# A change to a kernel

A Trainium2 kernel in Tile for eight cores. Each change is traced through the code before it is run; then its result is given, and at the end why.

## The inputs

From the reference program:

~~~python
D_MODEL = 2048
BATCH = 1
SEQ = 512
DEPTH = 1
CHUNK = 64
N_MIXERS = 4
CONV_KERNEL = 31
LN_EPS = 1e-5
RWKV_HEAD_DIM = 64
RWKV_HEADS = D_MODEL // RWKV_HEAD_DIM
DECAY_LORA = 96
AAA_LORA = 96
GATE_LORA = 256
GN_EPS = 64e-5
SHORT_KERNEL = 3
FOX_HEAD_DIM = 128
FOX_HEADS = D_MODEL // FOX_HEAD_DIM
Q_BLOCK = 128
D_FF = 4 * D_MODEL
RMS_EPS = 1e-6
kernel_name = "hybrid_conformer_rwkv7_shortconv_fox_trunk"
~~~

The reference program's inputs, by name, type and shape, before any split over the cores:

~~~text
x: bfloat16 [1, 512, 2048]
norm1_g: bfloat16 [1, 2048]
norm2_g: bfloat16 [1, 2048]
mlp_w1: bfloat16 [1, 2048, 8192]
mlp_w2: bfloat16 [1, 8192, 2048]
cc_w_in: bfloat16 [1, 2048, 4096]
cc_b_in: bfloat16 [1, 4096]
cc_dw: bfloat16 [1, 31, 2048]
cc_dw_b: bfloat16 [1, 2048]
cc_ln_g: bfloat16 [1, 2048]
cc_ln_b: bfloat16 [1, 2048]
cc_w_out: bfloat16 [1, 2048, 2048]
cc_b_out: bfloat16 [1, 2048]
rw_mu: bfloat16 [0, 6, 2048]
rw_w_rkv: bfloat16 [0, 3, 2048, 2048]
rw_w0: bfloat16 [0, 2048]
rw_w1: bfloat16 [0, 2048, 96]
rw_w2: bfloat16 [0, 96, 2048]
rw_a0: bfloat16 [0, 2048]
rw_a1: bfloat16 [0, 2048, 96]
rw_a2: bfloat16 [0, 96, 2048]
rw_g1: bfloat16 [0, 2048, 256]
rw_g2: bfloat16 [0, 256, 2048]
rw_k_k: bfloat16 [0, 2048]
rw_k_a: bfloat16 [0, 2048]
rw_r_k: bfloat16 [0, 32, 64]
rw_gn_g: bfloat16 [0, 2048]
rw_gn_b: bfloat16 [0, 2048]
rw_w_o: bfloat16 [0, 2048, 2048]
sc_w_in: bfloat16 [0, 2048, 6144]
sc_conv_w: bfloat16 [0, 3, 2048]
sc_w_out: bfloat16 [0, 2048, 2048]
fx_w_qkvf: bfloat16 [0, 2048, 6160]
fx_b_f: bfloat16 [0, 16]
fx_w_o: bfloat16 [0, 2048, 2048]
final_g: bfloat16 [2048]
~~~

## The kernel

This version passes the check below.

~~~python
from contextlib import ExitStack
import concourse.bass as bass
from concourse import mybir
BF = mybir.dt.bfloat16
F32 = mybir.dt.float32
ACT = mybir.ActivationFunctionType
ALU = mybir.AluOpType
AX = mybir.AxisListType
ALL = [list(range(8))]
M8 = ("core_a", "core_b", "hbm")
D = 2048
T = 512
KT = 16
KB = 1024
def input_shard_spec():
    return {
        "mlp_w1": (None, None, M8),
        "mlp_w2": (None, None, M8),
        "cc_w_out": (None, None, M8),
        "cc_dw": (None, None, M8),
        "cc_dw_b": (None, M8),
        "cc_ln_g": (None, M8),
        "cc_ln_b": (None, M8),
        "cc_b_out": (None, M8),
        "norm2_g": (None, M8),
        "final_g": (M8,),
    }
def kernel(tc, ins, outs):
    nc = tc.nc
    out = outs[0][0]
    pid = nc.sync.partition_id()
    with ExitStack() as ctx:
        sb = lambda name, bufs=1: ctx.enter_context(tc.sbuf_pool(name=name, bufs=bufs))
        big, ov, w1p, wp, hp, cp, sp = (sb(n) for n in ("big", "ov", "w1p", "wp", "hp", "cp", "sp"))
        pacc = ptp = ctx.enter_context(tc.psum_pool(name="pacc", bufs=6))
        pms = ctx.enter_context(tc.psum_pool(name="pms", bufs=2))
        xs = [big.tile([128, 2, D], BF, name=f"xs{h}", offset=8 * KB * h) for h in range(2)]
        xT = [big.tile([128, KT, 256], BF, name=f"xT{h}", offset=(16 + 8 * h) * KB) for h in range(2)]
        win = [big.tile([128, 4, 512], BF, name=f"win{c}", offset=(32 + 4 * c) * KB) for c in range(4)]
        ust = big.tile([128, 8, 32 + T], BF, name="ust", offset=48 * KB)
        wb = big.tile([128, 64, 32], BF, name="wb", offset=48 * KB + 8704)
        u = big.tile([128, 2, 4 + T], BF, name="u", offset=48 * KB + 12800)
        ctx.enter_context(tc.manual_schedule())
        x = ins["x"][0]
        w_in = ins["cc_w_in"][0].rearrange("(kt p) (i c) -> p kt i c", p=128, i=2)
        pbg = cp.tile([16, 128], BF, name="pbg")
        pb = cp.tile([14, 128], BF, name="pb")
        dwr = cp.tile([31, 256], BF, name="dwr")
        b_in = ins["cc_b_in"][0].rearrange("(i c) -> i c", i=2)
        xd = x.rearrange("(h t p) c -> h p t c", h=2, p=128)
        def load_x(h, i):
            nc.sync.dma_start(out=xs[h][:, :, 1024 * i:1024 * i + 1024], in_=xd[h, :, :, 1024 * i:1024 * i + 1024])
        def load_win(c):
            for i in range(2):
                nc.sync.dma_start(out=win[c][:, :, 256 * i:256 * i + 256], in_=w_in[:, 4 * c:4 * c + 4, i, bass.ds(pid * 256, 256)])
        load_x(0, 0)
        nc.scalar.dma_start(out=pbg[:], in_=ins["norm1_g"][0].rearrange("(k p) -> k p", p=128))
        load_x(0, 1)
        nc.scalar.dma_start(out=dwr[:], in_=ins["cc_dw"][0])
        for c in range(4):
            load_win(c)
        load_x(1, 0)
        load_x(1, 1)
        for i in range(2):
            nc.sync.dma_start(out=pb[10 + 2 * i:12 + 2 * i, :], in_=b_in[i, bass.ds(pid * 256, 256)].rearrange("(k p) -> k p", p=128))
        xo = wp.tile([128, 4, 256], BF, name="xo")
        nc.sync.dma_start(out=xo[:], in_=x[:, bass.ds(pid * 256, 256)].rearrange("(t p) c -> p t c", p=128))
        wout = wp.tile([128, KT, 256], BF, name="wout")
        wod = ins["cc_w_out"][0].rearrange("(kt p) c -> p kt c", p=128)
        for i in range(2):
            nc.sync.dma_start(out=wout[:, 8 * i:8 * i + 8, :], in_=wod[:, 8 * i:8 * i + 8, :])
        w1 = [w1p.tile([128, KT, 256], BF, name=f"w1_{i}", offset=8 * KB * i) for i in range(4)]
        w1d = ins["mlp_w1"][0].rearrange("(kt p) c -> p kt c", p=128)
        w2 = [big.tile([128, 8, 256], BF, name=f"w2_{m}", offset=4 * KB * m) for m in range(8)]
        w2d = ins["mlp_w2"][0].rearrange("(r m p) c -> p r m c", m=8, p=128)
        def load_w1(i, k, gate=True):
            if gate:
                nc.gpsimd.memset(w1[i][0:1, 8 * k, 0:2], 0.0)
            nc.sync.dma_start(out=w1[i][:, 8 * k:8 * k + 8, :], in_=w1d[:, 8 * k:8 * k + 8, 256 * i:256 * i + 256])
        def load_w2(m):
            nc.gpsimd.memset(w2[m][0:1, 0, 0:2], 0.0)
            nc.sync.dma_start(out=w2[m][:], in_=w2d[:, :, m, :])
        gF = cp.tile([128, 256], BF, name="gF")
        warm = cp.tile([128, 1], F32, name="warm")
        nc.vector.memset(warm[:], 0.0)
        nc.scalar.activation(warm[:], warm[:], ACT.Silu)
        ident = cp.tile([128, 128], BF, name="ident")
        identf = cp.tile([128, 128], F32, name="identf")
        for t_ in (ident, identf):
            nc.gpsimd.memset(t_[:], 0.0)
            nc.gpsimd.affine_select(out=t_[:], in_=t_[:], compare_op=ALU.not_equal, fill=1.0, base=0, pattern=[[-1, 128]], channel_multiplier=1)
        mhalf = cp.tile([128, 2], F32, name="mhalf")
        nc.gpsimd.memset(mhalf[:], -0.5)
        rev = cp.tile([31, 32], BF, name="rev")
        nc.gpsimd.memset(rev[:], 0.0)
        nc.gpsimd.affine_select(out=rev[:], in_=rev[:], compare_op=ALU.not_equal, fill=0.5, base=-30, pattern=[[1, 32]], channel_multiplier=1)
        ones = cp.tile([128, 1], BF, name="ones")
        onesf = cp.tile([128, 128], F32, name="onesf")
        nc.gpsimd.memset(ones[:], 1.0)
        nc.gpsimd.memset(onesf[:], 1.0)
        nc.gpsimd.memset(u[:, :, 0:4], 0.0)
        nc.gpsimd.memset(ust[:, :, 0:32], 0.0)
        for i, n in enumerate(["cc_dw_b", "cc_ln_g", "cc_ln_b", "cc_b_out", "norm2_g"]):
            nc.gpsimd.dma_start(out=pb[2 * i:2 * i + 2, :], in_=ins[n][0].rearrange("(k p) -> k p", p=128))
        wps = pms.tile([128, 128], F32, tag="ms", name="wps")
        for i in range(26):
            nc.tensor.matmul(wps[:], lhsT=ident[:], rhs=ident[:], start=True, stop=True)
        gps = pms.tile([128, 16], BF, tag="ms", name="gps")
        nc.tensor.transpose(gps[:], pbg[:], ident[0:16, 0:16])
        parg = cp.tile([128, 16], F32, name="parg")
        nc.vector.tensor_copy(parg[:], gps[:])
        par = cp.tile([128, 14], F32, name="par")
        hbg = cp.tile([128, 2], F32, name="hbg")
        def params():
            pps = pms.tile([128, 14], BF, tag="ms", name="pps")
            nc.tensor.transpose(pps[:], pb[:], ident[0:14, 0:14])
            nc.vector.tensor_copy(par[:], pps[:])
            nc.vector.tensor_scalar(hbg[:], par[:, 12:14], 0.5, None, ALU.mult)
        col = lambda b: (lambda m: par[:, b + m:b + m + 1])
        g1 = lambda kt: parg[:, kt:kt + 1]
        dwb, lng, lnb, bo, g2, bv = col(0), col(2), col(4), col(6), col(8), col(10)
        wc = cp.tile([128, 64], BF, name="wc")
        mask = cp.tile([128, 32], BF, name="mask")
        def taps():
            wcp = pms.tile([128, 8, 8], F32, tag="ms", name="wcp")
            for g in range(8):
                for j in range(4):
                    nc.tensor.matmul(wcp[32 * j:32 * j + 32, g, :], lhsT=dwr[:, 32 * g:32 * g + 32], rhs=rev[:, j::4], start=True, stop=True, tile_position=(0, 32 * j))
            nc.vector.tensor_copy(wc[:], wcp[:].rearrange("p g b -> p (g b)"))
        def block_taps():
            nc.vector.tensor_reduce(out=mask[:], in_=ident[:].rearrange("p (j c) -> p c j", j=4), axis=AX.X, op=ALU.max)
            nc.gpsimd.tensor_tensor(wb[:], wc[:].unsqueeze(2).to_broadcast([128, 64, 32]), mask[:].unsqueeze(1).to_broadcast([128, 64, 32]), ALU.mult)
        ssq = cp.tile([128, 4, 2], F32, name="ssq")
        rstd1 = cp.tile([128, 4], F32, name="rstd1")
        rB = cp.tile([128, T], F32, name="rB")
        def tr_mm(h, c):
            tp = ptp.tile([128, 4, 256], BF, tag="bank", name="tp")
            for k in range(4):
                for t in range(2):
                    nc.tensor.transpose(tp[:, k, t * 128:(t + 1) * 128], xs[h][:, t, (4 * c + k) * 128:(4 * c + k + 1) * 128], ident[:])
            return tp
        def tr_evac(h, c, tp):
            for k in range(4):
                kt = 4 * c + k
                if c % 2 == 0:
                    nc.vector.tensor_scalar(xT[h][:, kt, :], tp[:, k, :], g1(kt), None, ALU.mult)
                else:
                    nc.scalar.activation(xT[h][:, kt, :], tp[:, k, :], ACT.Copy, scale=g1(kt))
        def sumsq_s(h, t, i):
            junk = sp.tile([128, 1024], BF, tag="junk", name="junk")
            nc.scalar.activation(junk[:], xs[h][:, t, 1024 * i:1024 * i + 1024], ACT.Square, accum_out=ssq[:, 2 * h + t, i:i + 1])
        def sumsq_v(h, t, i):
            xv = xs[h][:, t, 1024 * i:1024 * i + 1024]
            junk2 = sp.tile([128, 1024], BF, tag="junk2", name="junk2")
            nc.vector.scalar_tensor_tensor(junk2[:], xv, 1.0, xv, ALU.mult, ALU.mult, accum_out=ssq[:, 2 * h + t, i:i + 1])
        def rstd(h):
            s1 = sp.tile([128, 2], F32, tag="s1", name="s1", bufs=2)
            nc.vector.tensor_reduce(out=s1[:], in_=ssq[:, 2 * h:2 * h + 2, :], axis=AX.X, op=ALU.add)
            nc.vector.tensor_scalar(s1[:], s1[:], 1.0 / D, 1e-6, ALU.mult, ALU.add)
            nc.gpsimd.tensor_tensor(rstd1[:, 2 * h:2 * h + 2], s1[:], mhalf[:], ALU.pow)
        def rstd_rows(h):
            dg = sp.tile([128, 2, 128], F32, tag="dg", name="dg")
            rp = pms.tile([128, 256], F32, tag="ms", name="rp")
            for t in range(2):
                nc.vector.tensor_scalar(dg[:, t, :], identf[:], rstd1[:, 2 * h + t:2 * h + t + 1], None, ALU.mult)
                nc.tensor.matmul(rp[:, t * 128:(t + 1) * 128], lhsT=onesf[:], rhs=dg[:, t, :], start=True, stop=True)
            nc.scalar.copy(rB[:, 256 * h:256 * h + 256], rp[:])
        def glu_pre(h, m, pv, pg):
            r = rB[:, 256 * h:256 * h + 256]
            tg = sp.tile([128, 256], F32, tag="tg", name="tg", bufs=2)
            nc.vector.tensor_tensor(tg[:], pg, r, ALU.mult)
            tv = sp.tile([128, 256], F32, tag="tv", name="tv", bufs=2)
            nc.vector.tensor_tensor(tv[:], pv, r, ALU.mult)
            th = sp.tile([128, 256], F32, tag="th", name="th", bufs=2)
            nc.scalar.activation(th[:], tg[:], ACT.Tanh, bias=hbg[:, m:m + 1], scale=0.5)
            tb = sp.tile([128, 256], F32, tag="tb", name="tb", bufs=2)
            nc.scalar.activation(tb[:], tv[:], ACT.Identity, bias=bv(m))
            return th, tb
        def glu_post(h, m, th, tb):
            nc.vector.scalar_tensor_tensor(u[:, m, 4 + 256 * h:260 + 256 * h], th[:], 1.0, tb[:], ALU.add, ALU.mult)
        def s1_mm(h, m, vg, kt, ps):
            nc.tensor.matmul(ps[:], lhsT=win[kt // 4][:, kt % 4, vg * 256 + m * 128:vg * 256 + (m + 1) * 128], rhs=xT[h][:, kt, :], start=kt == 0, stop=kt == KT - 1)
        def conv_sel(h, m, gb):
            t0 = 256 * h
            sel = ptp.tile([128, 2, 256], F32, tag="bank", name="sel")
            for gg in range(2):
                gi = 2 * gb + gg
                for j in range(4):
                    nc.tensor.matmul(sel[32 * j:32 * j + 32, gg, :], lhsT=ident[:, 32 * gi:32 * gi + 32], rhs=u[:, m, 4 + t0 - j:260 + t0 - j], start=True, stop=True, tile_position=(0, 32 * j))
            return sel
        def conv_sel_evac(h, m, gb, eng, sel):
            t0 = 256 * h
            g0 = 4 * m + 2 * gb
            dst = ust[:, g0:g0 + 2, 32 + t0:288 + t0]
            if eng == "v":
                nc.vector.tensor_copy(dst, sel[:])
            else:
                nc.scalar.copy(dst, sel[:])
        def conv_taps(h, m):
            t0 = 256 * h
            cv = pacc.tile([128, 256], F32, tag="bank", name="cv")
            for b in range(8):
                for gi in range(4):
                    g = 4 * m + gi
                    nc.tensor.matmul(cv[32 * gi:32 * gi + 32, :], lhsT=wb[:, 8 * g + b, :], rhs=ust[:, g, 32 + t0 - 4 * b:288 + t0 - 4 * b], start=b == 0, stop=b == 7, tile_position=(0, 32 * gi))
            return cv
        def conv_evac(m, cv, u2, u2s):
            nc.vector.tensor_scalar(u2[:, m, :], cv[:], dwb(m), None, ALU.add)
            nc.scalar.activation(u2s[:, m, :], cv[:], ACT.Square, bias=dwb(m))
        def conv_stats(h, u2, u2s):
            st = pms.tile([128, 4], F32, tag="ms", name="st")
            for i, src in enumerate((u2, u2s)):
                for t in range(2):
                    for m in range(2):
                        nc.tensor.matmul(st[:, 2 * i + t:2 * i + t + 1], lhsT=src[:, m, t * 128:(t + 1) * 128], rhs=ones[:], start=m == 0, stop=m == 1)
            stm = cp.tile([128, 4], F32, name=f"stm{h}")
            nc.vector.tensor_copy(stm[:], st[:])
            return stm
        def ln_rstd(sta):
            tot = sp.tile([128, 4], F32, tag="tot", name="tot", bufs=2)
            nc.vector.tensor_reduce(out=tot[:], in_=sta[:].rearrange("p r t -> p t r"), axis=AX.X, op=ALU.add)
            mr = sp.tile([128, 4], F32, tag="mr", name="mr", bufs=2)
            var = sp.tile([128, 2], F32, tag="var", name="var", bufs=2)
            nc.vector.tensor_scalar(mr[:, 0:2], tot[:, 0:2], 1.0 / D, None, ALU.mult)
            nc.vector.tensor_tensor(var[:], mr[:, 0:2], mr[:, 0:2], ALU.mult)
            nc.vector.scalar_tensor_tensor(var[:], tot[:, 2:4], 1.0 / D, var[:], ALU.mult, ALU.subtract)
            nc.vector.tensor_scalar(var[:], var[:], 0.0, 1e-5, ALU.max, ALU.add)
            nc.gpsimd.tensor_tensor(mr[:, 2:4], var[:], mhalf[:], ALU.pow)
            return mr
        def ln_rows(mr):
            sm = pms.tile([128, 4, 128], F32, tag="ms", name="sm")
            dgl = sp.tile([128, 4, 128], F32, tag="dgl", name="dgl")
            for i in range(4):
                nc.vector.tensor_scalar(dgl[:, i, :], identf[:], mr[:, i:i + 1], None, ALU.mult)
                nc.tensor.matmul(sm[:, i, :], lhsT=onesf[:], rhs=dgl[:, i, :], start=True, stop=True)
            return sm
        def ln_silu(h, u2, sm, send):
            smv = sm[:].rearrange("p (a t) c -> p a (t c)", a=2)
            d = sp.tile([128, 2, 256], BF, tag="d", name="d")
            nn = sp.tile([128, 2, 256], BF, tag="nn", name="nn")
            for m in range(2):
                smine = cp.tile([128, 256], BF, name=f"smine{h}{m}")
                nc.vector.tensor_tensor(d[:, m, :], u2[:, m, :], smv[:, 0, :], ALU.subtract)
                nc.vector.tensor_tensor(nn[:, m, :], d[:, m, :], smv[:, 1, :], ALU.mult)
                nc.scalar.activation(smine[:], nn[:, m, :], ACT.Silu, bias=lnb(m), scale=lng(m))
                send(m, smine)
        x1t = cp.tile([128, 4, 256], BF, name="x1t")
        def wout_stage(h, sall, send):
            t0 = 256 * h
            x1g = [cp.tile([128, 256], BF, name=f"x1g{h}{mo}") for mo in range(2)]
            x1b = sp.tile([128, 2, 256], BF, tag="x1b", name="x1b")
            ys = []
            for mo in range(2):
                y = pacc.tile([128, 256], F32, tag="bank", name="y")
                for t in range(2):
                    nc.tensor.matmul(y[:, t * 128:(t + 1) * 128], lhsT=xo[:, 2 * h + t, mo * 128:(mo + 1) * 128], rhs=ident[:], start=t == 0, stop=False, skip_group_check=True)
                for i in range(KT):
                    m, r = i // 8, i % 8
                    nc.tensor.matmul(y[:], lhsT=wout[:, 2 * r + m, mo * 128:(mo + 1) * 128], rhs=sall[m][:, r, :], start=False, stop=i == KT - 1, skip_group_check=True)
                nc.vector.tensor_scalar(x1g[mo][:], y[:], bo(mo), g2(mo), ALU.add, ALU.mult)
                send(mo, x1g[mo])
                nc.scalar.activation(x1b[:, mo, :], y[:], ACT.Identity, bias=bo(mo))
            return x1b
        def wout_sq(x1b):
            x1s = sp.tile([128, 2, 256], BF, tag="x1s", name="x1s")
            nc.scalar.activation(x1s[:], x1b[:], ACT.Square)
            return x1s
        def wout_rest(h, x1b, x1s):
            sq = pms.tile([128, 2], F32, tag="ms", name="sq")
            for t in range(2):
                for mo in range(2):
                    nc.tensor.matmul(sq[:, t:t + 1], lhsT=x1s[:, mo, t * 128:(t + 1) * 128], rhs=ones[:], start=mo == 0, stop=mo == 1)
            sqm = cp.tile([128, 2], F32, name=f"sqm{h}")
            nc.vector.tensor_copy(sqm[:], sq[:])
            for t in range(2):
                tp = ptp.tile([128, 256], BF, tag="bank", name="xtp")
                for mo in range(2):
                    nc.tensor.transpose(tp[:, mo * 128:(mo + 1) * 128], x1b[:, mo, t * 128:(t + 1) * 128], ident[:])
                nc.scalar.copy(x1t[:, 2 * h + t, :], tp[:])
            return sqm
        sta = [cp.tile([128, 8, 4], F32, name=f"sta{h}") for h in range(2)]
        sall = [[ov.tile([128, 8, 256], BF, name=f"sall{h}{m}", offset=8 * KB * h + 4 * KB * m) for m in range(2)] for h in range(2)]
        xall = [[wp.tile([128, 8, 256], BF, name=f"xall{h}{mo}") for mo in range(2)] for h in range(2)]
        sqa = [cp.tile([128, 8, 2], F32, name="sqa0"), None]
        rs2 = cp.tile([128, 4], F32, name="rs2")
        hid = [hp.tile([128, 8, 8, 256], BF, name="hid0"), big.tile([128, 8, 8, 256], BF, name="hid1", offset=32 * KB)]
        def mlp1(cc, h, mp, sem, mid=None):
            hm = ov.tile([128, 2, 256], BF, tag="hm", name="hm", bufs=4, offset=0)
            for mi in range(2):
                p = pacc.tile([128, 256], F32, tag="bank", name="h1")
                for i in range(KT):
                    mo, r = i // 8, i % 8
                    nc.tensor.matmul(p[:], lhsT=w1[mp][:, 2 * r + mo, mi * 128:(mi + 1) * 128], rhs=xall[h][mo][:, r, :], start=i == 0, stop=i == KT - 1)
                hr = ov.tile([128, 256], F32, tag="hr", name="hr", bufs=2, offset=4 * KB)
                nc.scalar.activation(hr[:], p[:], ACT.Relu)
                nc.vector.tensor_tensor(hm[:, mi, :], hr[:], p[:], ALU.mult)
                if mi == 0 and mid is not None:
                    mid()
            dst = hid[h][:, :, 2 * mp:2 * mp + 2, :]
            inc = cc.remote_dma_broadcast_einops(dst.rearrange("p r m f -> p r (m f)"), hm[:].rearrange("p m f -> p (m f)"), remote_sem=sem, repeat="R p f -> S p R f")
            cc.wait_inc(sem, inc, acquire=[dst])
        shared = [a[:] for a in (*sta, *sall[0], *sall[1], *xall[0], *xall[1], sqa[0], hid[0])]
        with tc.collective(replica_groups=ALL, shared_outs=shared, sems=16) as cc:
            def ag(i, dst, src, pat="R p f -> S p R f"):
                inc = cc.remote_dma_broadcast_einops(dst, src, remote_sem=cc.sems[i], repeat=pat)
                cc.wait_inc(cc.sems[i], inc, acquire=[dst])
            def send_x(h):
                return lambda mo, x1g: ag(4 + 2 * h + mo, xall[h][mo][:], x1g[:])
            def send_s(h):
                return lambda m, sm: ag(2 * h + m, sall[h][m][:], sm[:])
            def ag_sq(h, sqm):
                ag(8 + h, sqa[h][:], sqm[:])
            def rms2(h):
                s2 = sp.tile([128, 2], F32, tag="s2", name="s2", bufs=2)
                nc.vector.tensor_reduce(out=s2[:], in_=sqa[h][:].rearrange("p r t -> p t r"), axis=AX.X, op=ALU.add)
                nc.vector.tensor_scalar(s2[:], s2[:], 1.0 / D, 1e-6, ALU.mult, ALU.add)
                nc.vector.reciprocal(rs2[:, 2 * h:2 * h + 2], s2[:])
            ps = [[pacc.tile([128, 256], F32, tag="bank", name="s1") for m in range(2)] for vg in range(2)]
            def s1a(c, ms=(0, 1)):
                for m in ms:
                    for kt in range(4 * c, 4 * c + 4):
                        for vg in (1, 0):
                            s1_mm(0, m, vg, kt, ps[vg][m])
            def conv_u(h):
                u2 = sp.tile([128, 2, 256], BF, tag="u2", name="u2", bufs=2)
                u2s = sp.tile([128, 2, 256], BF, tag="u2s", name="u2s")
                return u2, u2s
            tps = [tr_mm(0, c) for c in range(4)]
            for c in range(4):
                tr_evac(0, c, tps[c])
            for t in range(2):
                sumsq_s(0, t, 0)
                sumsq_v(0, t, 1)
            rstd(0)
            taps()
            block_taps()
            s1a(0)
            s1a(1)
            rstd_rows(0)
            params()
            s1a(2)
            s1a(3)
            g0 = glu_pre(0, 0, ps[0][0][:], ps[1][0][:])
            glu_post(0, 0, *g0)
            g0 = glu_pre(0, 1, ps[0][1][:], ps[1][1][:])
            tp0, tp1 = tr_mm(1, 0), tr_mm(1, 1)
            sel = [conv_sel(0, 0, i) for i in range(2)]
            conv_sel_evac(0, 0, 0, "v", sel[0])
            conv_sel_evac(0, 0, 1, "s", sel[1])
            glu_post(0, 1, *g0)
            sel = [conv_sel(0, 1, i) for i in range(2)]
            conv_sel_evac(0, 1, 0, "v", sel[0])
            conv_sel_evac(0, 1, 1, "s", sel[1])
            load_w1(0, 0, False)
            load_w1(0, 1, False)
            u2a, u2s = conv_u(0)
            cv = conv_taps(0, 0)
            conv_evac(0, cv, u2a, u2s)
            cv = conv_taps(0, 1)
            tr_evac(1, 0, tp0)
            tr_evac(1, 1, tp1)
            conv_evac(1, cv, u2a, u2s)
            tp2 = tr_mm(1, 2)
            ag(14, sta[0][:], conv_stats(0, u2a, u2s)[:])
            tp3 = tr_mm(1, 3)
            tr_evac(1, 2, tp2)
            tr_evac(1, 3, tp3)
            load_w1(1, 0)
            load_w1(1, 1)
            for t in range(2):
                sumsq_s(1, t, 0)
            sumsq_s(1, 0, 1)
            sumsq_v(1, 1, 1)
            p2 = [[None] * 2 for _ in range(2)]
            def s1b(m):
                for vg in (1, 0):
                    p2[vg][m] = pacc.tile([128, 256], F32, tag="bank", name="s1")
                    for kt in range(KT):
                        s1_mm(1, m, vg, kt, p2[vg][m])
            mr = ln_rstd(sta[0])
            rstd(1)
            s1b(0)
            sm = ln_rows(mr)
            ln_silu(0, u2a, sm, send_s(0))
            load_w1(2, 0)
            s1b(1)
            rstd_rows(1)
            g0 = glu_pre(1, 0, p2[0][0][:], p2[1][0][:])
            glu_post(1, 0, *g0)
            g0 = glu_pre(1, 1, p2[0][1][:], p2[1][1][:])
            glu_post(1, 1, *g0)
            x1b0 = wout_stage(0, sall[0], send_x(0))
            load_w1(2, 1)
            u2b, u2s = conv_u(1)
            for m in range(2):
                sel = [conv_sel(1, m, i) for i in range(2)]
                conv_sel_evac(1, m, 0, "v", sel[0])
                conv_sel_evac(1, m, 1, "s", sel[1])
            for m in range(2):
                conv_evac(m, conv_taps(1, m), u2b, u2s)
            ag(15, sta[1][:], conv_stats(1, u2b, u2s)[:])
            load_w1(3, 0)
            load_w1(3, 1)
            load_w2(0)
            mr = ln_rstd(sta[1])
            x1s0 = wout_sq(x1b0)
            mlp1(cc, 0, 0, cc.sems[10])
            mlp1(cc, 0, 1, cc.sems[11], lambda: ln_silu(1, u2b, ln_rows(mr), send_s(1)))
            load_w2(1)
            ag_sq(0, wout_rest(0, x1b0, x1s0))
            load_w2(2)
            mlp1(cc, 0, 2, cc.sems[12])
            rms2(0)
            x1b1 = wout_stage(1, sall[1], send_x(1))
            load_w2(3)
            mlp1(cc, 0, 3, cc.sems[13])
            x1s1 = wout_sq(x1b1)
            load_w2(4)
        sqa1 = cp.tile([128, 8, 2], F32, name="sqa1")
        with tc.collective(replica_groups=ALL, shared_outs=[hid[1][:], sqa1[:]], sems=5, stream="mlp") as cc:
            def sq1():
                sqm = wout_rest(1, x1b1, x1s1)
                inc = cc.remote_dma_broadcast_einops(sqa1[:], sqm[:], remote_sem=cc.sems[4], repeat="R p f -> S p R f")
                cc.wait_inc(cc.sems[4], inc, acquire=[sqa1[:]])
            for mp in range(4):
                mlp1(cc, 1, mp, cc.sems[mp], sq1 if mp == 1 else None)
                if mp < 3:
                    load_w2(5 + mp)
        sqa[1] = sqa1
        rms2(1)
        nc.sync.dma_start(out=gF[:], in_=ins["final_g"][:].partition_broadcast(128))
        epsf = cp.tile([128, 1], F32, name="epsf")
        nc.vector.memset(epsf[:], 1e-6)
        def mlp2(tt):
            h, t = tt // 2, tt % 2
            z = pacc.tile([128, 256], F32, tag="bank", name="z")
            i = 0
            for mp in range(4):
                for r in range(8):
                    for mi in range(2):
                        m = 2 * mp + mi
                        nc.tensor.matmul(z[:], lhsT=hid[h][:, r, m, t * 128:(t + 1) * 128], rhs=w2[m][:, r, :], start=i == 0, stop=i == 63)
                        i += 1
            return z
        def finish_z(tt, z):
            x2 = ov.tile([128, 256], F32, tag="x2", name="x2", bufs=2, offset=8 * KB)
            nc.vector.scalar_tensor_tensor(x2[:], z[:], rs2[:, tt:tt + 1], x1t[:, tt, :], ALU.mult, ALU.add)
            pk = ov.tile([128, 129], F32, tag="pk", name="pk", bufs=2, offset=10 * KB)
            junk = ov.tile([128, 256], BF, tag="junk3", name="junk3", bufs=2, offset=12 * KB)
            nc.scalar.activation(junk[:], x2[:], ACT.Square, accum_out=pk[:, 128:129])
            nc.vector.tensor_tensor(pk[:, 0:128].bitcast(BF), x2[:], gF[:], ALU.mult)
            return pk
        fin = [w1p.tile([128, 8, 129], F32, name=f"fin{t}", offset=4128 * t) for t in range(4)]
        with tc.collective(replica_groups=ALL, shared_outs=[f[:] for f in fin], sems=4, stream="fin") as cc:
            def send_z(tt, z):
                pk = finish_z(tt, z)
                f = fin[tt]
                inc = cc.remote_dma_broadcast_einops(f[:], pk[:], remote_sem=cc.sems[tt], repeat="R p f -> S p R f")
                cc.wait_inc(cc.sems[tt], inc, acquire=[f[:]])
            def last(tt):
                f = fin[tt]
                s3 = sp.tile([128, 1], F32, tag="s3", name="s3", bufs=2)
                nc.vector.tensor_reduce(out=s3[:], in_=f[:, :, 128:129].rearrange("p r o -> p (r o)"), axis=AX.X, op=ALU.add)
                nc.scalar.activation(s3[:], s3[:], ACT.Sqrt, bias=epsf[:], scale=1.0 / D)
                nc.vector.reciprocal(s3[:], s3[:])
                ot = w1p.tile([128, 8, 256], BF, tag="ot", name="ot", bufs=2, offset=16896)
                nc.vector.tensor_scalar(ot[:, 0:4, :], f[:, 0:4, 0:128].bitcast(BF), s3[:], None, ALU.mult)
                nc.scalar.activation(ot[:, 4:8, :], f[:, 4:8, 0:128].bitcast(BF), ACT.Copy, scale=s3[:])
                od = out[tt * 128:(tt + 1) * 128, :].rearrange("p (r f) -> p r f", r=8)
                nc.sync.dma_start(out=od[:, 0:4, :], in_=ot[:, 0:4, :])
                nc.sync.dma_start(out=od[:, 4:8, :], in_=ot[:, 4:8, :])
            z = mlp2(0)
            for tt in range(4):
                send_z(tt, z)
                if tt < 3:
                    z = mlp2(tt + 1)
                last(tt)
~~~

## The check

Each version is built for the chip and then run in the instruction-level simulator with its race detector on. The run must end, and the outputs must be finite and agree with the reference within bounds. A version can fail by a data race, a semaphore race, a deadlock, NaN or inf, wrong values, a read of memory that it has not written, or a refusal by the build. The simulator fills memory that was never written with NaN and refuses most reads of bytes that still belong to an earlier tile. Tile gives a tile its slot at its first write; tiles of one tag take their slots in the order in which the code first writes them, while other ready work may be reordered; a deadlock over slots is found when the kernel is built.

## Change 1, to the kernel above

~~~diff
--- before.py
+++ after.py
@@ -57,12 +57,11 @@
         nc.scalar.dma_start(out=pbg[:], in_=ins["norm1_g"][0].rearrange("(k p) -> k p", p=128))
         load_x(0, 1)
         nc.scalar.dma_start(out=dwr[:], in_=ins["cc_dw"][0])
+        nc.sync.dma_start(out=pb[10:14, :].rearrange("(i k) p -> i k p", k=2), in_=b_in[:, bass.ds(pid * 256, 256)].rearrange("i (k p) -> i k p", p=128))
         for c in range(4):
             load_win(c)
         load_x(1, 0)
         load_x(1, 1)
-        for i in range(2):
-            nc.sync.dma_start(out=pb[10 + 2 * i:12 + 2 * i, :], in_=b_in[i, bass.ds(pid * 256, 256)].rearrange("(k p) -> k p", p=128))
         xo = wp.tile([128, 4, 256], BF, name="xo")
         nc.sync.dma_start(out=xo[:], in_=x[:, bass.ds(pid * 256, 256)].rearrange("(t p) c -> p t c", p=128))
         wout = wp.tile([128, KT, 256], BF, name="wout")
@@ -334,35 +333,33 @@
             rstd(0)
             taps()
             block_taps()
+            params()
             s1a(0)
             s1a(1)
+            s1a(2)
             rstd_rows(0)
-            params()
-            s1a(2)
             s1a(3)
             g0 = glu_pre(0, 0, ps[0][0][:], ps[1][0][:])
+            g1_ = glu_pre(0, 1, ps[0][1][:], ps[1][1][:])
             glu_post(0, 0, *g0)
-            g0 = glu_pre(0, 1, ps[0][1][:], ps[1][1][:])
-            tp0, tp1 = tr_mm(1, 0), tr_mm(1, 1)
+            glu_post(0, 1, *g1_)
+            tpb = [tr_mm(1, c) for c in range(3)]
             sel = [conv_sel(0, 0, i) for i in range(2)]
             conv_sel_evac(0, 0, 0, "v", sel[0])
             conv_sel_evac(0, 0, 1, "s", sel[1])
-            glu_post(0, 1, *g0)
             sel = [conv_sel(0, 1, i) for i in range(2)]
             conv_sel_evac(0, 1, 0, "v", sel[0])
             conv_sel_evac(0, 1, 1, "s", sel[1])
             load_w1(0, 0, False)
             load_w1(0, 1, False)
             u2a, u2s = conv_u(0)
-            cv = conv_taps(0, 0)
-            conv_evac(0, cv, u2a, u2s)
-            cv = conv_taps(0, 1)
-            tr_evac(1, 0, tp0)
-            tr_evac(1, 1, tp1)
-            conv_evac(1, cv, u2a, u2s)
-            tp2 = tr_mm(1, 2)
+            tr_evac(1, 0, tpb[0])
+            tr_evac(1, 1, tpb[1])
+            conv_evac(0, conv_taps(0, 0), u2a, u2s)
+            conv_evac(1, conv_taps(0, 1), u2a, u2s)
+            tp2 = tpb[2]
+            tp3 = tr_mm(1, 3)
             ag(14, sta[0][:], conv_stats(0, u2a, u2s)[:])
-            tp3 = tr_mm(1, 3)
             tr_evac(1, 2, tp2)
             tr_evac(1, 3, tp3)
             load_w1(1, 0)
@@ -370,7 +367,7 @@
             for t in range(2):
                 sumsq_s(1, t, 0)
             sumsq_s(1, 0, 1)
-            sumsq_v(1, 1, 1)
+            sumsq_s(1, 1, 1)
             p2 = [[None] * 2 for _ in range(2)]
             def s1b(m):
                 for vg in (1, 0):
@@ -378,9 +375,9 @@
                     for kt in range(KT):
                         s1_mm(1, m, vg, kt, p2[vg][m])
             mr = ln_rstd(sta[0])
-            rstd(1)
             s1b(0)
             sm = ln_rows(mr)
+            rstd(1)
             ln_silu(0, u2a, sm, send_s(0))
             load_w1(2, 0)
             s1b(1)
~~~

### Trace

1. Hunks in order.
 - Hunk 1: two sync DMAs into `pb[10:12]` and `pb[12:14]` become one DMA issued before `load_win`; its destination is `pb[10:14, :].rearrange("(i k) p -> i k p", k=2)`.
 - Hunk 2a: `params()` moves ahead of `s1a(0)` and `rstd_rows(0)` goes after `s1a(2)`. These touch tag `ms` and `par`, `hbg`, `rB`.
 - Hunk 2b: both `glu_pre` calls precede both `glu_post` calls (tags `tg`, `tv`, `th`, `tb`).
 - Hunk 2c: three `tr_mm(1, c)` run before the selections, and `tr_evac(1, 0)` and `tr_evac(1, 1)` precede the taps. `tr_mm(1, 3)` precedes `conv_stats` (tag `bank`, six slots).
 - Hunk 3: `sumsq_v(1, 1, 1)` becomes `sumsq_s(1, 1, 1)` (`junk`, `ssq[:, 3, 1]`).
 - Hunk 4: `rstd(1)` moves after `ln_rows(mr)`.

2. Shapes of the new DMA. `b_in` is [2, 2048]. The source slice is [2, 256] and becomes [2, 2, 128], with steps 2048, 128, 1 and offset `pid * 256`. The last core reads from 1792 to 2047, which is in bounds. The source's outer two dims cannot merge, because 2048 is not 2 × 128. The destination has the same counts, 2 × 2 × 128. Element order is value columns first (i = 0), then gate columns (i = 1). By flat indexing the rows are 10, 11, 12, 13, which is what `bv = col(10)` and `par[:, 12:14]` expect.

3. Does the chip address the destination by that flat reading? Its pattern is [step 2 rows, 2], [step 1 row, 2], [1, 128]. The middle dim is not the leading one and steps a whole partition. The Trainium skill, on DMA bandwidth and descriptors, says that such an SBUF-side pattern builds and runs but mis-addresses. The DGE takes the partition from dim 0 only and applies later steps inside that partition's row. The skill's own example, a tensor viewed as `(k p) f -> p k f`, is another view of this class. Its exemption is for a destination walked through a DGE shape register. Here the register value `pid` enters the source offset, and the destination is static.

4. The trips by hand. For i = 0, k = 0 the data goes to partition 10, bytes 0 to 255 of `pb`, which is correct. For i = 0, k = 1 the step of one row is 128 elements, so it goes to partition 10, bytes 256 to 511 from the start of `pb`. That is past the 256-byte row. For i = 1, k = 0 it goes to partition 12, correctly. For i = 1, k = 1 it runs past the row in partition 12. Partitions 11 and 13 of `pb` receive nothing. The neighbouring bytes belong to whatever `cp` places after `pb`.

5. Does another line write rows 11 and 13? The GpSimd loop is `out=pb[2 * i:2 * i + 2, :]` for i from 0 to 4, which covers rows 0 to 9. The removed loop wrote 10 to 13. No memset touches `pb`. Then `nc.tensor.transpose(pps[:], pb[:], ident[0:14, 0:14])` reads all 14 rows, 11 and 13 included, so the read reaches bytes that were never written. `par[:, 11]` feeds `bv(1)`, and `par[:, 13]` feeds `hbg[:, 1]`. If the simulator instead follows flat indexing, all four rows are written. The printed lines do not show which it does.

6. Can moving `params()` block PE? `pps` follows `wps`, `gps` and `wcp` in tag `ms`, which has two slots. `gps` is read by the `parg` copy and `wcp` by the `wc` copy, both before `params()`. The `pb` loads wait on nothing that PE produces later. `rp` comes after `pps`, which is released by the `par` copy. This is safe.

7. Do the paired `glu_pre` calls exceed their tags? `tg`, `tv`, `th` and `tb` each have bufs=2, and two of each are written before the posts. `g1_` does not shadow `g1`. `glu_post(0, 1)` now precedes `conv_sel(0, 0, ·)`, and its columns 4 to 259 of `u[:, 1]` are read only by `conv_sel(0, 1, ·)`. `hbg` and `bv` are written by the earlier `params()`.

8. Do the six `bank` slots close into a cycle? Four transposes of half 0 take four slots, and `ps[1][0]` and `ps[0][0]` take the other two. `ps[1][1]` and `ps[0][1]` follow slots released by `tr_evac(0, ·)`. Next, `tpb[0]` to `tpb[2]` hold three slots, and the glu reads free all four `ps` slots. `sel` 00, 01 and 10 fill the other three. The fourth selection waits for one release. `conv_sel_evac(0, 0, 0, "v", sel[0])` gives one and depends only on earlier PE work. If the scheduler picked `tpb[0]`'s slot instead, `tr_evac(1, 0, tpb[0])` on VectorE stands before any tap evacuation and needs only written data. No cycle appears.

9. Then `tr_evac(1, 0)` and `tr_evac(1, 1)` free two slots. The two `cv` tiles and `tp3` come after them, with `tpb[2]` alone still held. Both `s1b(0)` tiles follow the evacuations of `tp2` and `tp3`. The `xT[1]` chunks 0 to 3 are all written before `s1b(0)` reads them.

10. Is `ssq` complete for `rstd(1)`? For half 1, ScalarE now writes [2,0], [3,0], [2,1] and [3,1], each with `accum_out`. The single `junk` slot only serialises work within that engine. `rstd(1)` reads `ssq[:, 2:4]`, and its result is first needed by `rstd_rows(1)` after `s1b(1)`. `mr` and `s1` are separate tags, and `mhalf` is only read. The late position is harmless.

11. Do the moved pieces disturb the collective? `ag(14, ...)` still sends `stm0` after `conv_stats`, with the same semaphore index and destination. `tr_mm(1, 3)` only adds PE work before it. The sends keep their order and their semaphores, so a semaphore race is unlikely.

12. Weighing. The reordering closes through slot releases and data dependencies. The deciding place is the merged `pb` DMA, whose middle dim steps partitions. By the stated addressing it leaves rows 11 and 13 unwritten and spills past the row in partitions 10 and 12, and the transpose then reads those rows. The forecast is a failure on a read of unwritten memory, with NaN as the nearby form. A pass remains possible if the simulator indexes the pattern flat.

Verdict before the run: it reads memory that it has not written, or goes out of bounds (chance of passing: 42 in 100).

### Result

The version read memory that it had not written, or went out of bounds.

~~~text
concourse.bass_interp.WorkerFailure: Worker process crashed during simulation: 1 (exit code 1), 2 (exit code 1), 3 (exit code 1), 4 (exit code 1), 5 (exit code 1), 6 (exit code 1), 7 (exit code 1), 8 (exit code 1)
Worker 1 raised ValueError: pb_137: access pattern [[256, 2], [1, 256]] at element offset 1280, with 2-byte elements, spans bytes [0, 512) of each partition, counted from the tensor's first byte there, but the tensor's bytes there are [0, 256). On trn2 a run past the end does not wrap into the next partition: it lands on whatever is allocated after the tensor in the same one. Keep the access inside the tensor, or allocate one tensor that covers the whole range
(The other workers' errors are in this exception's `raised`, and on stderr.)
~~~

## Trying a fix

Steps 3 and 4 found this fault. In the message, element offset 1280 is row 10 of `pb`, `[256, 2]` steps two rows, and `[1, 256]` is the k step merged with the columns: 512 bytes against a row of 256. Each i gets its own DMA, with rows leading.

~~~diff
--- before.py
+++ after.py
@@ -58,5 +58,6 @@
         load_x(0, 1)
         nc.scalar.dma_start(out=dwr[:], in_=ins["cc_dw"][0])
-        nc.sync.dma_start(out=pb[10:14, :].rearrange("(i k) p -> i k p", k=2), in_=b_in[:, bass.ds(pid * 256, 256)].rearrange("i (k p) -> i k p", p=128))
+        for i in range(2):
+            nc.sync.dma_start(out=pb[10 + 2 * i:12 + 2 * i, :], in_=b_in[i, bass.ds(pid * 256, 256)].rearrange("(k p) -> k p", p=128))
         for c in range(4):
             load_win(c)
~~~

Each destination is now two whole rows with the partition dim leading, so rows 10 to 13 are filled inside 256 bytes each, still ahead of `load_win`. The new risk is small: one more DMA. The first fault hid the reordered transposes, selections and `rstd(1)`; the six `bank` slots and two `ms` slots show no cycle when counted, so a pass is likely. Chance of passing: 86 in 100.

The patched version passed the check.

The run confirms that the two-row loads end the out-of-bounds access and that the remaining hunks pass together, though none was tested alone; the patched version was not run on a chip. The patch cures the fault and gives up only the merge of two loads into one: they keep their early place before `load_win`. No other printed load views `pb` or another on-chip destination that way.

## Why change 1 failed

The rule that decides the case is that only dim 0 of an SBUF-side pattern selects partitions, and every later dim must stay within the tensor's bytes of one partition. The Trainium skill's page on DMA bandwidth and descriptors states it. Before the change, each load named two rows of `pb` with the row as dim 0.

A chip would be harmed: the skill reports the same mis-addressing measured on trn2. Rows 11 and 13 would get nothing from this load, though `params()` transposes them into `bv(1)` and `hbg[:, 1]`, and the spill would land in whatever follows `pb` in partitions 10 and 12 (this kernel on a chip: not run).

The trace in hindsight. Steps 3 and 4 decided it. Step 5's doubt whether the simulator indexes flat is settled: it does not. Step 12's order is imprecise, since the out-of-bounds DMA is refused itself; the message does not mention the transpose's later read. The pass of the patched version, which keeps the hunks of steps 6 to 11, supports their closings in the simulator. Step 7 has a false sentence: columns 4 to 259 of `u[:, 1]` are not "read only by `conv_sel(0, 1, ·)`". `conv_sel(1, 1, ·)` reads columns 257 to 259 as well, for j from 1 to 3, but it comes later, so the step's closing stands.

To carry over. When several SBUF loads are merged into one DMA through a rearranged view, check that only dim 0 steps partitions and that every later dim, contiguous merges included, stays within the tile's bytes per partition.
